# A change to a kernel

A Trainium2 kernel in Tile. Each change is traced through the code before it is run; then its result is given, and at the end why.

## The inputs

From the reference program:

~~~python
D_MODEL = 1024
BATCH = 1
SEQ = 1024
DEPTH = 1
GDN_HEADS = 4
GDN_HEAD_DIM = 128
GDN_WIDTH = GDN_HEADS * GDN_HEAD_DIM
GDN_CONV = 4
GDN_CHUNK = 64
DIL_HEADS = 8
DIL_HEAD_DIM = 64
DIL_WIDTH = DIL_HEADS * DIL_HEAD_DIM
DIL_PATTERNS = ((128, 1), (512, 4), (2048, 16))
BAND_BLOCK = 128
MIX_WIDTH = GDN_WIDTH + DIL_WIDTH
IN_COLS = 3 * GDN_WIDTH + GDN_WIDTH + 2 * GDN_HEADS + 3 * DIL_WIDTH
D_FF = 2816
FFN_CONV = 3
EPS = 1e-6
kernel_name = "hymba_gdn_dilated_convffn"
_drawn_inputs = setup_inputs
def setup_inputs(seed: int = 0) -> dict:
    key = jax.random.key(seed)
    ks = jax.random.split(key, 14)
    f32 = jnp.float32
    x = jax.random.normal(ks[0], (BATCH, SEQ, D_MODEL), f32)
    norm1_w = 1.0 + 0.02 * jax.random.normal(ks[1], (DEPTH, D_MODEL), f32)
    w_in = jax.random.normal(ks[2], (DEPTH, D_MODEL, IN_COLS), f32) * D_MODEL ** -0.5
    conv_qkv_w = jax.random.normal(ks[3], (DEPTH, GDN_CONV, 3 * GDN_WIDTH), f32) * GDN_CONV ** -0.5
    a_log = jnp.log(jax.random.uniform(ks[4], (DEPTH, GDN_HEADS), f32, 1.0, 16.0))
    dt = jnp.exp(jax.random.uniform(ks[5], (DEPTH, GDN_HEADS), f32, math.log(1e-3), math.log(1e-1)))
    dt_bias = dt + jnp.log(-jnp.expm1(-dt))
    gdn_norm_w = 1.0 + 0.02 * jax.random.normal(ks[6], (DEPTH, GDN_HEAD_DIM), f32)
    w_out = jax.random.normal(ks[7], (DEPTH, MIX_WIDTH, D_MODEL), f32) * MIX_WIDTH ** -0.5
    norm2_w = 1.0 + 0.02 * jax.random.normal(ks[8], (DEPTH, D_MODEL), f32)
    w_up = jax.random.normal(ks[9], (DEPTH, D_MODEL, 2 * D_FF), f32) * D_MODEL ** -0.5
    ffn_conv_w = jax.random.normal(ks[10], (DEPTH, FFN_CONV, 2 * D_FF), f32) * FFN_CONV ** -0.5
    w_down = jax.random.normal(ks[11], (DEPTH, D_FF, D_MODEL), f32) * D_FF ** -0.5
    final_norm_w = 1.0 + 0.02 * jax.random.normal(ks[12], (D_MODEL,), f32)
    return {"x": x, "norm1_w": norm1_w, "w_in": w_in, "conv_qkv_w": conv_qkv_w,
            "a_log": a_log, "dt_bias": dt_bias, "gdn_norm_w": gdn_norm_w, "w_out": w_out,
            "norm2_w": norm2_w, "w_up": w_up, "ffn_conv_w": ffn_conv_w, "w_down": w_down,
            "final_norm_w": final_norm_w}
def setup_inputs(seed=0):
    import zlib
    import numpy as np
    out = dict(_drawn_inputs(seed))
    spreads = {}
    factors = {'norm1_w': 3.633, 'gdn_norm_w': 6.476, 'norm2_w': 12.03, 'final_norm_w': 8.342}
    for name, (base, spread) in spreads.items():
        noise = np.random.default_rng([zlib.crc32(name.encode()), seed]).standard_normal(out[name].shape)
        drawn = base * np.exp(spread * noise) if base else spread * noise
        out[name] = __import__('jax').numpy.asarray(drawn.astype(out[name].dtype))
    for name, factor in factors.items():
        out[name] = (out[name] * factor).astype(out[name].dtype)
    return out
~~~

## The kernel

This version passes the check below. Parts that the changes do not touch are left out, as marked.

~~~python
import numpy as np
from contextlib import ExitStack
import concourse.bass as bass
import concourse.tile as tile
from concourse import mybir
F32 = mybir.dt.float32
F32R = mybir.dt.float32r
AF = mybir.ActivationFunctionType
OP = mybir.AluOpType
AX = mybir.AxisListType
PSUM = bass.MemoryType.PSUM
DRAM = bass.MemoryType.DRAM
P = 128
S = 1024
KT = 8
H = 4
NCH = 8
FT = 22
NEG = -1.0e30
APART = 0.5
EPS = 1e-6
SLOTS = {"kT": 2, "kU": 2, "dv": 2, "dw": 2, "kt": 4, "uy": 5, "qa": 4, "ev": 2, "go": 2, "Xa": 7, "Xb": 9}
TURNS = {"kT*": ("kT", "kU"), "dv*": ("dv", "dw"), "X": ("Xa",) * 7 + ("Xb",) * 9}
HTAGS = ("kU", "kU", "dw", "dw", "kt", "kt", "kt", "kt", "uy", "uy", "uy", "uy", "uy", "qa", "qa", "qa", "qa",
         "ev", "ev", "go", "go") + ("Xa",) * 7
R1TAGS = ("kU", "kt", "qa", "uy", "kt", "qa", "uy", "ev", "kU", "dw", "uy")
R2TAGS = ("kt", "kt", "uy", "uy", "qa", "qa", "ev", "go", "go", "dw", "Xa")
PTAGS = ("Xb",) * 9 + ("Xa",) * 2
TOKEN = "pe"
SLACK = 3.0
HOP = 0.5
ASLACK = 1.2
MSLACK = 1.5
MGAP = 0.6
DENSE = ([("k", 3), ("a", 0, 0), ("a", 0, 1)] + [(c, h) for h in range(4) for c in "qv"] + [("a", 0, 2)]
         + [("a", p, i) for p in (1, 2, 3) for i in range(3)] + [("z", h) for h in range(4)])
class Weave:
    def __init__(self):
        self.pe = 0.0
        self.free = {}
        self.ready = {}
        self.made = {}
        self.used = {}
        self.rings = {}
        self.streams = []
        self.done = set()
    def add(self, level, gen):
        self.streams.append([self.pe, level, len(self.streams), gen])
    def slot(self, tile, tag, bufs):
        ring = self.rings.setdefault(tag, [])
        name = tile.tensor.name
        self.ready[name] = self.used.get(ring[-bufs], 0.0) if len(ring) >= bufs else 0.0
        ring.append(name)
        return tile
    def slot_free(self, tag, bufs):
        ring = self.rings.get(tag, [])
        return self.used.get(ring[-bufs], 0.0) - self.pe if len(ring) >= bufs else 0.0
    def account(self, engine, us, outs, ins, lag):
        names = [a.tensor.name for a in outs + ins]
        free = max(self.free.get(engine, 0.0), self.pe)
        t = max([free] + [d.get(n, 0.0) for n in names for d in (self.ready, self.made)]) + us
        self.free[engine] = free + us
        for n in names:
            self.used[n] = max(self.used.get(n, 0.0), t + lag)
        for a in outs:
            self.ready[a.tensor.name] = t + lag
    def product(self, us, out, *ins):
        names = [a.tensor.name for a in ins] + [out.tensor.name]
        self.pe = max([self.pe] + [self.ready.get(n, 0.0) for n in names]) + us
        for n in names:
            self.used[n] = max(self.used.get(n, 0.0), self.pe + 0.25)
        self.made[out.tensor.name] = self.pe + 0.25
    def need(self, *tiles, slack=0.0):
        return max([0.0] + [self.ready.get(t.tensor.name, 0.0) for t in tiles]) - self.pe + slack
    def until(self, name):
        while name not in self.done:
            yield 0.3
    def run(self):
        idle = 0
        while self.streams:
            ready = [s for s in self.streams if s[0] <= self.pe]
            if not ready:
                self.pe = min(s[0] for s in self.streams)
                idle += 1
                assert idle < 4000, [(s[3].__name__, s[0]) for s in self.streams]
                continue
            s = min(ready, key=lambda s: s[1:3])
            before = self.pe
            try:
                s[0] = next(s[3]) + self.pe
            except StopIteration:
                self.streams.remove(s)
            if self.pe != before:
                idle = 0
class Engine:
    def __init__(self, wv, eng, name, fixed, per, lag=0.28):
        self.args = wv, eng, name, fixed, per, lag
    def __getattr__(self, op):
        wv, eng, name, fixed, per, lag = self.args
        def call(*a, **kw):
            aps = [x for x in a + tuple(kw.values()) if hasattr(x, "tensor")]
            acc = [kw["accum_out"]] if "accum_out" in kw else []
            n = float(np.prod(aps[0].shape[1:]))
            us = 0.3 + 0.165 * n if kw.get("op") == OP.pow else fixed + per * n
            wv.account(name, us, aps[:1] + acc, aps[1:], lag)
            return getattr(eng, op)(*a, **kw)
        return call
def hybrid_layer(tc, I, out):
    nc = tc.nc
    wv = Weave()
    ve = Engine(wv, nc.vector, "vector", 0.07, 0.00105)
    ac = Engine(wv, nc.scalar, "scalar", 0.12, 0.00085)
    po_ = Engine(wv, nc.gpsimd, "gpsimd", 0.15, 0.0021)
    sy = Engine(wv, nc.sync, "sync", 0.05, 0.00142, 2.2)
    es = ExitStack()
    cp = es.enter_context(tc.tile_pool(name="cp", bufs=1))
    wp = es.enter_context(tc.tile_pool(name="wp", bufs=1))
    lp = es.enter_context(tc.tile_pool(name="lp", bufs=1))
    sp = es.enter_context(tc.tile_pool(name="sp", bufs=1))
    pp_ = es.enter_context(tc.tile_pool(name="pp", bufs=2, space=PSUM))
    dp = es.enter_context(tc.tile_pool(name="dp", bufs=1, space=DRAM))
    def tile_(pool, shape, dt, name, tag, bufs):
        return wv.slot(pool.tile(list(shape), dt, name=name, tag=tag, bufs=bufs), tag, bufs)
    turns = {}
    def A(name, tag, dt=F32, shape=(P, 1024)):
        if tag in TURNS:
            i = turns[tag] = turns.get(tag, -1) + 1
            tag = TURNS[tag][i % len(TURNS[tag])]
        return tile_(lp, shape, dt, name, tag, SLOTS[tag])
    def X(name, dt=F32R):
        return A(name, "X", dt)
    def const(name, shape, src=None):
        t = cp.tile(list(shape), F32, name=name)
        if src is not None:
            sy.dma_start(t, src)
        return t
    order = mybir.DependencyInfo(mybir.DependencyClass.NoSync, mybir.DependencyReason.DATA)
    def after(inst, anchor, reason="keeps a slot free until it is needed"):
        tc.add_manual_dep(inst.ins, anchor.ins.name, order, reason=reason)
    def mm(dst, lhs, rhs, us, start=True, stop=True, **kw):
        tc.stamp_issue_order_token(nc.tensor.matmul(dst, lhs, rhs, start=start, stop=stop, **kw).ins, TOKEN)
        wv.product(us, dst, lhs, rhs)
    def tp(dst, src):
        tc.stamp_issue_order_token(nc.tensor.transpose(dst, src, ident).ins, TOKEN)
        wv.product(0.11, dst, src)
    def mm3(dst, lhs, rhs, first, last, **kw):
        us = 0.2135 * rhs[0].shape[-1] / 512
        mm(dst, lhs[0], rhs[0], us, first, False, **kw)
        mm(dst, lhs[0], rhs[1], us, False, False, **kw)
        mm(dst, lhs[1], rhs[0], us, False, last, **kw)
    def split(src, hi, lo):
        ac.activation(hi, src, AF.Copy)
        return ve.tensor_tensor(lo, src, hi.bitcast(F32), op=OP.subtract)
    def weight(src, n=1024):
        st = tile_(wp, [P, n], F32, "wst", "wst", 2)
        sy.dma_start(st, src)
        hi = tile_(wp, [P, n], F32R, "whi", "whi", 2)
        lo = tile_(wp, [P, n], F32R, "wlo", "wlo", 2)
        split(st, hi, lo)
        return hi, lo
    def wk(src):
        return [t.rearrange("p (k m) -> p k m", k=KT) for t in weight(src)]
    n1 = const("n1", [P, KT], I["n1"])
    mhalf = const("mhalf", [P, NCH])
    ve.memset(mhalf, -0.5)
    phalf = const("phalf", [P, NCH])
    ve.memset(phalf, 0.5)
    def rsqrt(dst, src, n):
        po_.tensor_tensor(dst, src, mhalf[:, :n], op=OP.pow)
    mixer = dp.tile([8, P, S], F32, name="mixer")
    mdram = dp.tile([H, 32, 1024], F32, name="mdram")
    gdram = dp.tile([NCH * H, P], F32, name="gdram")
    xdram = dp.tile([H, 32, 1024], F32, name="xdram")
    xtdram = dp.tile([H, 32, 1024], F32, name="xtdram")
    apark = dp.tile([4, 3, P, S], F32, name="apark")
    qpark = dp.tile([H, P, S], F32, name="qpark")
    atpark = dp.tile([H, P, S], F32, name="atpark")
    xpark = dp.tile([KT, P, S], F32, name="xpark")
    upark = dp.tile([FT, P, S], F32, name="upark")
    def bank(tag, name="ps"):
        return tile_(pp_, (P, 512), F32, name, tag, 2)
    def next_bank(tag, *tiles, slack=0.0):
        while max(wv.need(*tiles), wv.slot_free(tag, 2)) + slack > 1e-3:
            yield max(wv.need(*tiles), wv.slot_free(tag, 2)) + slack
        return bank(tag)
    def half(i):
        return slice(i * 512, i * 512 + 512)
    def v8(t):
        return t.rearrange("p (c t) -> p c t", c=NCH)
    warm = tile_(sp, [P, P], F32, "warm", "r1", 1)
    ve.memset(warm, 1.0)
    xs, xts = [], []
    acc = A("acc", "go")
    wk0 = []
    def split_x(xt, k, sl):
        hi, lo = xs[k]
        ac.activation(hi[:, sl], xt[:, sl], AF.Copy, scale=n1[:, k:k + 1])
        ve.scalar_tensor_tensor(lo[:, sl], xt[:, sl], n1[:, k:k + 1], hi[:, sl].bitcast(F32), op0=OP.mult,
                                op1=OP.subtract)
    for k in range(KT):
        xt = A("xt", ("kT*", "dv*")[k % 2])
        xts.append(xt)
        if k % 2 == 0:
            wst = tile_(wp, [P, 2, 384], F32, "wst", "wst", 2)
            whi, wlo = [A(nm, "uy", F32R, (P, 2, 384)) if k < 4 else A(nm, "kt", F32R, (P, 2, 384))
                        for nm in ("whi", "wlo")]
            wk0.append((whi, wlo))
        xs.append((X("xhi"), X("xlo")))
        if k == 0:
            sy.dma_start(wst[:, 0, :], I["w0"][0, :, 0])
            for h in range(2):
                sy.dma_start(xt[:, half(h)], I["xT"][:P, half(h)])
            sy.dma_start(wst[:, 1, :], I["w0"][0, :, 1])
            split(wst[:, 0, :], whi[:, 0, :], wlo[:, 0, :])
            for h in range(2):
                split_x(xt, 0, half(h))
            split(wst[:, 1, :], whi[:, 1, :], wlo[:, 1, :])
        else:
            if k % 2 == 0:
                sy.dma_start(wst, I["w0"][k // 2])
            sy.dma_start(xt, I["xT"][k * P:(k + 1) * P, :])
            if k % 2 == 0:
                wlast = split(wst, whi, wlo)
            split_x(xt, k, slice(0, S))
        sq = A("sq", "qa")
        ac.activation(sq, xt, AF.Square)
        if k == 0:
            sq0 = sq
        elif k == 1:
            ve.tensor_tensor(acc, sq0, sq, op=OP.add)
        else:
            inst = ve.tensor_tensor(acc, acc, sq, op=OP.add)
            if k == 6:
                after(inst, first_lo, "the products wait for these weights")
        if k == 4:
            first_lo = wlast
    ident = const("ident", [P, P], I["ident"])
    ones = const("ones", [P, 8])
    ve.memset(ones, 1.0)
    tri = tile_(sp, [P, P], F32, "tri", "r0", 1)
    sy.dma_start(tri, I["tri"])
    sel = const("sel", [P, 8], I["sel"])
    gcw = const("gcw", [P, 12, 4], I["gcw"])
    gnw = const("gnw", [P, 1], I["gnw"])
    alog = const("alog", [P, H], bass.AP(tensor=I["a_log"].tensor, offset=I["a_log"].offset, ap=[[0, P], [1, H]]))
    dtb = const("dtb", [P, H], bass.AP(tensor=I["dt_bias"].tensor, offset=I["dt_bias"].offset, ap=[[0, P], [1, H]]))
    gw2 = const("gw2", [P, 1])
    ve.tensor_scalar(gw2, gnw, 0.5, None, op0=OP.mult)
    wba = tile_(sp, [P, KT, 32], F32, "wba", "t1", 3)
    po_.memset(wba, 0.0)
    sy.dma_start(wba[:, :, :8], I["wba"])
    ve.tensor_tensor(wba[:, :, :8], wba[:, :, :8], n1[:, :, None].to_broadcast([P, KT, 8]), op=OP.mult)
    barow = A("barow", "go")
    wbank = bank("atr", "warm")
    for _ in range(18):
        mm(wbank[:, :P], warm, warm, 0.3)
    pst = [bank(t) for t in ("hf", "asc", "ch") for _ in range(2)]
    def first():
        for k in range(KT):
            w = wk0[k // 2]
            for i in range(6) if k else (0, 2, 4, 1, 3, 5):
                yield wv.need(*xs[k], *w)
                m, h = divmod(i, 2)
                wm = [t[:, k % 2, m * P:(m + 1) * P] for t in w]
                mm3(pst[i], wm, [t[:, half(h)] for t in xs[k]], k == 0, k == KT - 1)
        wv.done.add("first")
    rst = const("rst", [P, NCH])
    rstdB = const("rstdB", [P, S])
    def norms():
        yield wv.need(acc, slack=8.0)
        ssp = yield from next_bank("atr", acc)
        for c in range(NCH):
            mm(ssp[:, c:c + 1], acc[:, c * P:(c + 1) * P], ones[:, :1], 0.215)
            if c % 2:
                yield APART
        ve.tensor_scalar(rst, ssp[:, :NCH], 1.0 / 1024, EPS, op0=OP.mult, op1=OP.add)
        rsqrt(rst, rst, NCH)
        wv.done.add("rst")
        yield wv.need(rst)
        for h in range(2):
            pb = yield from next_bank("atr")
            for c in range(4):
                i = 4 * h + c
                tp(pb[:, c * P:(c + 1) * P], rst[:, i:i + 1].to_broadcast([P, P]))
            ve.tensor_copy(rstdB[:, half(h)], pb)
        wv.done.add("norms")
    beta = sp.tile([P, NCH, H], F32, name="beta")
    gc = sp.tile([P, NCH, H], F32, name="gc")
    ngam = sp.tile([P, NCH, H], F32, name="ngam")
    ngc = sp.tile([P, NCH, H], F32, name="ngc")
    def gates():
        yield wv.need(wba, xts[-1], slack=4.0)
        for h in range(2):
            pt = yield from next_bank("atr", wba, xts[-1])
            for k in range(KT):
                o = 32 * (k % 4)
                mm(pt[o:o + 32], wba[:, k, :], xts[k][:, half(h)], 0.23, k < 4, k >= 4, tile_position=(0, o))
                if k == 3:
                    yield APART
            ac.activation(barow[:, half(h)], pt, AF.Copy)
            yield APART
        yield wv.need(barow, slack=2.0)
        pt = yield from next_bank("atr", barow)
        for c in range(NCH):
            mm(pt[:, c * 8:(c + 1) * 8], barow[:, c * P:(c + 1) * P], sel, 0.215)
            if c % 2:
                yield APART
        yield from wv.until("rst")
        ba = sp.tile([P, NCH, 8], F32, name="ba")
        ve.tensor_tensor(ba, pt[:, :64].rearrange("p (c j) -> p c j", c=NCH),
                                rst[:, :, None].to_broadcast([P, NCH, 8]), op=OP.mult)
        ac.activation(beta, ba[:, :, :H], AF.Exp, scale=-1.0)
        ve.tensor_scalar(beta, beta, 1.0, None, op0=OP.add)
        ve.reciprocal(beta, beta)
        zt = sp.tile([P, NCH, H], F32, name="zt")
        ve.tensor_tensor(zt, ba[:, :, H:], dtb[:, None, :].to_broadcast([P, NCH, H]), op=OP.add)
        az = sp.tile([P, NCH, H], F32, name="az")
        ac.activation(az, zt, AF.Abs)
        ac.activation(az, az, AF.Exp, scale=-1.0)
        ac.activation(az, az, AF.Ln, bias=1.0)
        ve.scalar_tensor_tensor(az, zt, 0.0, az, op0=OP.max, op1=OP.add)
        ea = sp.tile([P, H], F32, name="ea")
        ac.activation(ea, alog, AF.Exp)
        g = sp.tile([P, NCH, H], F32, name="g")
        ve.scalar_tensor_tensor(g, az, -1.0, ea[:, None, :].to_broadcast([P, NCH, H]), op0=OP.mult,
                                       op1=OP.mult)
        pt = yield from next_bank("atr", g)
        g32 = g.rearrange("p c h -> p (c h)")
        mm(pt[:, :NCH * H], tri, g32, 0.215)
        mm(pt[:NCH * H, P:2 * P], g32, tri, 0.215)
        grow = tile_(sp, [NCH * H, P], F32, "grow", "osq", 1)
        ac.activation(grow, pt[:NCH * H, P:2 * P], AF.Copy)
        sy.dma_start(gdram, grow)
        ve.tensor_copy(gc, pt[:, :NCH * H].rearrange("p (c h) -> p c h", c=NCH))
        ve.tensor_scalar(ngc, gc, -1.0, None, op0=OP.mult)
        ac.activation(ngam, gc, AF.Exp)
        ve.tensor_scalar(ngam, ngam, -1.0, None, op0=OP.mult)
        wv.done.add("gates")
    def scaled(pair, name, by_class=False, tag="ev", t=None, hs=(0, 1)):
        if t is None:
            t = A(name, tag)
        for h in hs:
            sl = half(h)
            if by_class:
                ve.tensor_tensor(t[:, sl].rearrange("p (n c u) -> p n u c", n=4, c=4),
                                        pair[h].rearrange("p (n u c) -> p n u c", n=4, c=4),
                                        rstdB[:, sl].rearrange("p (n u c) -> p n u c", n=4, c=4), op=OP.mult)
            else:
                ve.tensor_tensor(t[:, sl], pair[h], rstdB[:, sl], op=OP.mult)
        return t
    klast = []
    kends = {}
    def conv_silu(pair, j, name, tag):
        xr = scaled(pair, "xr") if isinstance(pair, list) else pair
        y = A(name, tag)
        ac.activation(y, xr, AF.Copy, scale=gcw[:, j, 3:4])
        for d in (1, 2, 3):
            inst = ve.scalar_tensor_tensor(y[:, d:], xr[:, :S - d], gcw[:, j, 3 - d:4 - d], y[:, d:],
                                           op0=OP.mult, op1=OP.add)
            if j // 4 == 1 and d == 2 and klast:
                after(inst, klast[-1], "the keys before go first")
        if j // 4 != 1:
            ac.activation(y, y, AF.Silu)
            return y
        th = ac.activation(xr, y, AF.Tanh, scale=0.5)
        klast.append(ve.scalar_tensor_tensor(y, xr, 1.0, y, op0=OP.add, op1=OP.mult))
        kends[j - 4] = th, klast[-1]
        return y
    def silu2(pair, name):
        xr = scaled(pair, "xr")
        y = A(name, "ev")
        ac.activation(y, xr, AF.Tanh, scale=0.5)
        ve.scalar_tensor_tensor(y, y, 1.0, xr, op0=OP.add, op1=OP.mult)
        return y
    def small(name, bufs=2):
        return tile_(sp, (P, NCH), F32, name, name, bufs)
    G = [dict() for _ in range(H)]
    T = {}
    gated = {}
    def first_keys():
        xr = [scaled(pst[2 * h:2 * h + 2], "xr", tag=("ev", "ev", "qa")[h]) for h in range(3)]
        for h in range(3):
            T["k", h] = conv_silu(xr[h], 4 + h, "kT", "kT*")
            wv.add(3, kprep(h))
            yield wv.need(T["k", h])
    def dense():
        yield from wv.until("first")
        yield from wv.until("norms")
        wv.add(2, first_keys())
        nxt = None
        for i, col in enumerate(DENSE):
            kind, h = col[:2]
            if kind == "z":
                yield from wv.until(("o", h))
            w = nxt or wk(I["wi"][i])
            if i + 1 < len(DENSE):
                nxt = wk(I["wi"][i + 1])
            pair = []
            for hh in range(2):
                pt = bank("hf")
                yield wv.need(pt, *w)
                for k in range(KT):
                    mm3(pt, [t[:, k, :] for t in w], [t[:, half(hh)] for t in xs[k]], k == 0, k == KT - 1)
                    yield 0.0
                pair.append(pt)
                if kind == "k":
                    if hh == 0:
                        xr = A("xr", "go")
                    scaled(pair, "xr", t=xr, hs=(hh,))
            if kind == "k":
                T["k", h] = conv_silu(xr, 4 + h, "kT", "kT*")
                wv.add(3, kprep(h))
            elif kind == "q":
                q = conv_silu(pair, h, "qT", "qa")
                wv.add(4, qprep(h, q))
            elif kind == "v":
                v = conv_silu(pair, 8 + h, "vT", "qa")
                wv.add(4, vprep(h, v))
            elif kind == "z":
                og = gated[h] = A("og", "kT*")
                sy.dma_start(og, mixer[h])
                ve.tensor_tensor(og, og, silu2(pair, "zz"), op=OP.mult)
            else:
                sy.dma_start(apark[h, col[2]], scaled(pair, "aqkv", True))
                wv.done.add(col)
        wv.done.add("dense")
    def tokens(src, dst, scale=None, ss=None):
        for hh in range(2):
            pt = yield from next_bank("atr", src)
            for c in range(4):
                i = 4 * hh + c
                tp(pt[:, c * P:(c + 1) * P], src[:, i * P:(i + 1) * P])
            if dst is not None and scale is None:
                ac.activation(dst[:, half(hh)], pt, AF.Copy)
            for c in range(4):
                i = 4 * hh + c
                if scale is not None:
                    ac.activation(dst[:, i * P:(i + 1) * P], pt[:, c * P:(c + 1) * P], AF.Copy,
                                         scale=scale[:, i:i + 1])
                if ss is not None:
                    sq = tile_(sp, [P, P], F32, "sq", "osq", 1)
                    ac.activation(sq, pt[:, c * P:(c + 1) * P], AF.Square, accum_out=ss[:, i:i + 1])
        return dst
    def kprep(h):
        d = G[h]
        kT = T["k", h]
        yield from wv.until("gates")
        yield wv.need(gc)
        dec = A("dec", ("dv", "dw")[h % 2])
        gend = small("gend")
        gel = small("gel")
        rows = gdram.rearrange("(c h) t -> h c t", h=H)[h]
        sy.dma_start(v8(dec), bass.AP(tensor=rows.tensor, offset=rows.offset, ap=[[0, P]] + list(rows.ap)))
        late = "the rows may come later than the keys"
        after(ve.tensor_copy(gel, v8(dec)[:, :, P - 1]), kends[h][1], late)
        for c in range(NCH):
            inst = ac.activation(v8(dec)[:, c, :], v8(dec)[:, c, :], AF.Identity, bias=ngc[:, c, h:h + 1])
            after(inst, kends[h][0], late)
        po_.affine_select(v8(dec), v8(dec), pattern=[[0, NCH], [1, P]], compare_op=OP.is_ge, fill=NEG,
                                base=0, channel_multiplier=-1)
        ve.tensor_tensor(gend, gel, gc[:, :, h], op=OP.subtract)
        ac.activation(dec, dec, AF.Exp)
        eg = small("eg")
        ac.activation(eg, gend, AF.Exp)
        ge = small("ge", 4)
        ac.activation(ge, gel, AF.Exp)
        yield wv.need(kT, slack=SLACK)
        ssk = small("ssk")
        d["ktok"] = yield from tokens(kT, A("ktok", "kt"), None, ssk)
        ve.tensor_scalar(ssk, ssk, 4.0 * EPS, None, op0=OP.add)
        nk = small("nk", 4)
        po_.tensor_tensor(nk, ssk, phalf, op=OP.pow)
        bp = small("bp", 4)
        ve.reciprocal(bp, ssk)
        ve.tensor_tensor(bp, bp, beta[:, :, h], op=OP.mult)
        ke = small("ke", 4)
        ve.tensor_tensor(ke, bp, eg, op=OP.mult)
        um = A("um", "uy", shape=(P, NCH, P))
        for c0 in range(0, NCH, 4):
            pt = yield from next_bank("atr")
            for c in range(4):
                cs = slice((c0 + c) * P, (c0 + c + 1) * P)
                mm(pt[:, c * P:(c + 1) * P], kT[:, cs], kT[:, cs], 0.215)
            for c in range(4):
                i = c0 + c
                ve.scalar_tensor_tensor(um[:, i, :], pt[:, c * P:(c + 1) * P], bp[:, i:i + 1],
                                               dec[:, i * P:(i + 1) * P], op0=OP.mult, op1=OP.mult)
        md = mdram[h].rearrange("(c r) (j i) -> r j c i", r=4, j=32)
        for r in range(4):
            b = slice(32 * r, 32 * r + 32)
            sy.dma_start(md[r], um[b, :, b])
        d.update(kT=kT, dec=dec, ge=ge, nk=nk, bp=bp, ke=ke, um=um)
        wv.done.add(("k", h))
        if all(("k", i) in wv.done for i in range(H)):
            forward_sub()
    def qprep(h, qT):
        d = G[h]
        yield from wv.until(("k", h))
        yield wv.need(qT, slack=SLACK)
        ssq = small("ssq")
        yield from tokens(qT, None, None, ssq)
        ve.tensor_scalar(ssq, ssq, 128.0, 128.0 * EPS, op0=OP.mult, op1=OP.add)
        rq = small("rq", 4)
        rsqrt(rq, ssq, NCH)
        at = A("at", "qa", shape=(P, NCH, P))
        for c0 in range(0, NCH, 4):
            pt = yield from next_bank("atr")
            for c in range(4):
                cs = slice((c0 + c) * P, (c0 + c + 1) * P)
                mm(pt[:, c * P:(c + 1) * P], d["kT"][:, cs], qT[:, cs], 0.215)
            for c in range(4):
                i = c0 + c
                ve.scalar_tensor_tensor(at[:, i, :], pt[:, c * P:(c + 1) * P], d["bp"][:, i:i + 1],
                                               d["dec"][:, i * P:(i + 1) * P], op0=OP.mult, op1=OP.mult)
        sy.dma_start(atpark[h], at.rearrange("p c t -> p (c t)"))
        gq = small("gq", 4)
        ve.scalar_tensor_tensor(gq, ngam[:, :, h], -1.0, rq, op0=OP.mult, op1=OP.mult)
        sy.dma_start(qpark[h], qT)
        d.update(rq=rq, gq=gq)
        wv.done.add(("q", h))
    def vprep(h, vT):
        yield from wv.until(("q", h))
        yield wv.need(vT, slack=SLACK)
        G[h]["vtok"] = yield from tokens(vT, A("vtok", ("dv", "dw")[h % 2]), G[h]["nk"])
        wv.done.add(("v", h))
    def forward_sub():
        mt_t = A("mt", "go")
        sy.dma_start(mt_t, mdram.rearrange("h p f -> (h p) f"))
        mt = mt_t.rearrange("p (j i) -> p j i", j=32)
        xi_t = A("xi", "go")
        xi = xi_t.rearrange("p (i c) -> p i c", i=32)
        tmp = tile_(sp, [P, 256], F32, "tmp", "t1", 3)
        po_.memset(xi, 0.0)
        po_.affine_select(xi, xi, pattern=[[1, 32], [-1, 32]], compare_op=OP.not_equal, fill=1.0, base=0,
                                channel_multiplier=0)
        for j in range(31):
            ni, ncol = 31 - j, j + 1
            tv = tmp[:, :ni * ncol].rearrange("p (i c) -> p i c", i=ni)
            ve.tensor_tensor(tv, mt[:, j, j + 1:, None].to_broadcast([P, ni, ncol]),
                                    xi[:, j, None, :ncol].to_broadcast([P, ni, ncol]), op=OP.mult)
            ve.tensor_tensor(xi[:, j + 1:, :ncol], xi[:, j + 1:, :ncol], tv, op=OP.subtract)
        ve.tensor_copy(mt, xi.rearrange("p i c -> p c i"))
        sy.dma_start(xtdram.rearrange("h p f -> (h p) f"), mt_t)
        anchor = sy.dma_start(xdram.rearrange("h p f -> (h p) f"), xi_t)
        for p in range(2):
            wv.add(2, merge(p, anchor))
    mlast = [0.0]
    def apart():
        while wv.pe < mlast[0] + MGAP:
            yield mlast[0] + MGAP - wv.pe
    def merge(pair, anchor):
        tag = ("asc", "ch")[pair]
        yield wv.need(xdram)
        hs2 = (2 * pair, 2 * pair + 1)
        yts = [G[h].pop("um") for h in hs2]
        x64 = A("x64", "go", shape=(P, 2, NCH, 64))
        after(po_.memset(x64, 0.0), anchor)
        xd = xdram[2 * pair:2 * pair + 2].rearrange("h (c r) (i j) -> r i (h c) j", r=4, i=32)
        for r in range(4):
            b, o = slice(32 * r, 32 * r + 32), 32 * (r % 2)
            sy.dma_start(x64[b, :, :, o:o + 32].rearrange("p h c j -> p (h c) j"), xd[r])
        for e in range(2):
            xtd = xtdram[hs2[e]].rearrange("(c r) (j i) -> r j c i", r=4, j=32)
            for r in range(4):
                b = slice(32 * r, 32 * r + 32)
                sy.dma_start(yts[e][b, :, b], xtd[r])
        halves = [(slice(64 * p, 64 * p + 32), slice(64 * p + 32, 64 * p + 64)) for p in range(2)]
        w1p = bank(tag)
        yield wv.need(w1p, x64, *yts, slack=18.0)
        w1v = w1p.rearrange("p (h c j) -> p h c j", h=2, c=NCH)
        w1 = tile_(sp, [P, 2, NCH, 32], F32, "w1", "t2", 2)
        for e in range(2):
            yield from apart()
            for c in range(NCH):
                for a, b in halves:
                    mm(w1v[b, e, c, :], yts[e][a, c, b], x64[a, e, c, 0:32], 0.03)
            mlast[0] = wv.pe
        for b, op in ((halves[0][1], True), (halves[1][1], False)):
            if op:
                ac.activation(w1[b], w1v[b], AF.Copy)
            else:
                ve.tensor_copy(w1[b], w1v[b])
        y1p = bank(tag)
        yield wv.need(y1p, w1, slack=MSLACK)
        y1v = y1p.rearrange("p (h c j) -> p h c j", h=2, c=NCH)
        for e in range(2):
            yield from apart()
            for c in range(NCH):
                for a, b in halves:
                    mm(y1v[a, e, c, :], w1[b, e, c, :], yts[e][b, c, b], 0.03)
                b = halves[0][1]
                mm(y1v[b, e, c, :], yts[e][b, c, b], w1[b, e, c, :], 0.03)
            mlast[0] = wv.pe
        for a, b in halves:
            for e in range(2):
                ac.activation(yts[e][a, :, b], y1v[a, e], AF.Copy, scale=-1.0)
        ve.tensor_scalar(x64[32:64, :, :, 0:32], y1v[32:64], -1.0, None, op0=OP.mult)
        lo, up = slice(0, 64), slice(64, 128)
        w2p = [bank(tag) for _ in range(2)]
        yield wv.need(*w2p, x64, *yts, slack=MSLACK)
        w2 = []
        for e in range(2):
            yield from apart()
            w2v = w2p[e].rearrange("p (c j) -> p c j", c=NCH)
            for c in range(NCH):
                mm(w2v[up, c, :], yts[e][lo, c, up], x64[lo, e, c, :], 0.11)
            mlast[0] = wv.pe
            w2.append(tile_(sp, [P, NCH, 64], F32, "w2", "t2", 2))
            if e == 0:
                ac.activation(w2[e][up], w2v[up], AF.Copy)
            else:
                ve.tensor_copy(w2[e][up], w2v[up])
        for e in range(2):
            y2p = bank(tag)
            yield wv.need(y2p, w2[e], slack=MSLACK)
            yield from apart()
            y2v = y2p.rearrange("p (c j) -> p c j", c=NCH)
# ... lines 618 to 626 left out
    def chain_load(h, s):
        t = A("qat", "go" if s == 1 and h < 2 else "qa", shape=(P, 2, 512))
        sy.dma_start(t[:, 0, :], qpark[h][:, half(s)])
        sy.dma_start(t[:, 1, :], atpark[h][:, half(s)])
        return t
    ct = []
    def chain(h):
# ... lines 634 to 646 left out
        for c in range(NCH):
# ... lines 648 to 659 left out
            else:
                yield wv.need(ps, st, slack=HOP)
                mm(ps[:, 0:P], kT[:, cs], st, 0.215)
                r = tile_(sp, [P, P], F32, "r", "r" + tg, 1)
                ve.scalar_tensor_tensor(r, ps[:, 0:P], ngam[:, c, h:h + 1], vtok[:, cs], op0=OP.mult, op1=OP.add)
                yield wv.need(r, slack=HOP)
            mm(ps[:, P:2 * P], yt[:, c, :], r, 0.215)
            w = tile_(sp, [P, P], F32, "w", "w" + tg, 1)
# ... lines 668 to 671 left out
            if c < NCH - 1:
                yield wv.need(wke, slack=HOP)
                mm(ps[:, 2 * P:3 * P], ktok[:, cs], wke, 0.215)
                sn = sts[:, c % 2, :]
                if c == 0:
                    ve.tensor_copy(sn, ps[:, 2 * P:3 * P])
                else:
                    ve.scalar_tensor_tensor(sn, st, ge[:, c:c + 1], ps[:, 2 * P:3 * P], op0=OP.mult, op1=OP.add)
            yield wv.need(w, qa, slack=HOP)
            po = yield from next_bank("atr")
            if c:
                mm(po[:, P:2 * P], qT, st, 0.215)
# ... lines 684 to 694 left out
        rsqrt(ms, ms, NCH)
        po_.tensor_tensor(v8(vtok), v8(vtok), ms[:, :, None].to_broadcast([P, NCH, P]), op=OP.mult)
        wv.add(1, finish(h, vtok))
    def finish(h, osb):
        for hh in range(2):
            pt = yield from next_bank("atr", osb)
            for c in range(4):
                i = 4 * hh + c
                tp(pt[:, c * P:(c + 1) * P], osb[:, i * P:(i + 1) * P])
            ot = tile_(sp, [P, 512], F32, "ot", "t2", 2)
            ac.activation(ot, pt, AF.Copy, scale=gw2)
            sy.dma_start(mixer[h][:, half(hh)], ot)
        wv.done.add(("o", h))
    def by_block(t):
        return t.rearrange("p (n c u) -> p n c u", n=NCH, c=4)
    def att_load(pi):
        qT, kT, vT = [A(nm, "uy") for nm in ("qT", "kT", "vT")]
        for i, t in ((2, vT), (0, qT), (1, kT)):
            sy.dma_start(t, apark[pi, i])
        return qT, kT, vT
    def att_values(vT):
        vn, vc = A("vn", "kt"), A("vc", "kt")
        for hh in range(2):
            pt = yield from next_bank("atr", vT, slack=ASLACK * (hh == 0))
            for c in range(4):
                i = 4 * hh + c
# ... lines 721 to 727 left out
    HALVES = (slice(0, 64), slice(64, 128))
    def attention():
# ... lines 730 to 737 left out
        def mask(n):
            i, o, step, w, m = {0: (0, 128, 352, 128, 2), 1: (1, 0, 128, 128, 3), 2: (1, 384, 128, 128, 3),
                                3: (0, 608, 128, 128, 3)}.get(n, (0, 0, 480 - 32 * n, 256, 2))
            t = mks[i]
            return bass.AP(tensor=t.tensor, offset=t.offset + o, ap=[t.ap[0], [step, m], [1, w]]), m
        def scores(it):
# ... lines 744 to 760 left out
            for e in range(2):
                ve.tensor_tensor_reduce(out=sm[:, e, :wd].rearrange("p (a b) -> p a b", a=m),
                                        in0=pss[e][:, :wd].rearrange("p (a b) -> p a b", a=m), in1=mv, scale=-0.125,
                                        scalar=-NEG, op0=OP.add, op1=OP.min, accum_out=mn[:, e:e + 1])
            for e in range(2):
                ac.activation(sm[:, e, :wd], sm[:, e, :wd], AF.Exp, bias=mn[:, e:e + 1], scale=-1.0,
                              accum_out=den[:, e:e + 1])
            ve.reciprocal(den, den)
# ... lines 769 to 771 left out
        def turn(it):
            sm, wd, n1_ = it["sm"], it["wd"], it["n1"]
            it["pt"] = []
            for e in range(2):
                pt = tile_(sp, [P, 256], F32, "pt", "t1", 3)
                it["pt"].append(pt)
                pp = bank("atr")
                yield wv.need(pp, sm)
                for i in range(wd // P):
                    tp(pp[:, i * P:(i + 1) * P], sm[:, e, i * P:(i + 1) * P])
                ve.tensor_copy(pt[:, :n1_], pp[:, :n1_])
                ac.activation(it["pb"][e][:, it["u"]].rearrange("p b t -> p (b t)"), pp[:, n1_:wd], AF.Copy)
        def values(it):
            u = it["u"]
            yield wv.need(it["po"], *it["pt"])
            for i in range(it["n1"] // P):
                for e, er in enumerate(HALVES):
                    mm(it["po"][er, u * P:(u + 1) * P], v8(it["vn"])[:, it["k0"] // P + i, er],
                       it["pt"][e][:, i * P:(i + 1) * P], 0.12, u == 0 and i == 0, False, skip_group_check=True)
        def merge_classes(g):
            vcv = g["vc"].rearrange("p (c b d) -> p c b d", c=4, b=2)
            po, nb = g["po"], g["nb"]
            yield wv.need(*g["pb"])
            for c in range(4):
                for b in range(nb):
                    for e in range(2):
                        er = slice(64 * e, 64 * e + 64)
                        mm(po[er].rearrange("p (u t) -> p u t", u=4)[:, :, 32 * c:32 * c + 32],
                           vcv[:, c, b, er], g["pb"][e][:, :, b, 32 * c:32 * c + 32], 0.14,
                           False, c == 3 and b == nb - 1, skip_group_check=True)
        def give(g):
            po, hh = g["po"], g["hh"]
            oT = tile_(sp, [P, 512], F32, "oT", "t2", 2)
            ve.tensor_copy(oT.rearrange("p (n u c) -> p n c u", n=4, c=4),
                           po.rearrange("p (n c u) -> p n c u", n=4, c=4))
            if g["pi"] < 3 or hh == 0:
                sy.dma_start(mixer[4 + g["pi"]][:, half(hh)], oT)
            else:
                last["oT"] = oT
            if hh == 1:
                wv.done.add(("o", 4 + g["pi"]))
# ... lines 813 to 847 left out
    MORDER = (0, 4, 1, 5, 2, 6, 3, 7)
    def load_residual(m):
        x1[m] = A("x1", "kT")
        sy.dma_start(x1[m], I["xT"][m * P:(m + 1) * P, :])
# ... lines 852 to 907 left out
    B = {n: [None] * 4 for n in ("B11", "B21", "B22", "T1", "T2", "T3", "T4")}
    hcount = [0]
    def block(name, tag):
        t = A(name, tag, F32R, (P, 2, 512))
        return t[:, 0, :], t[:, 1, :]
    def hblock(name, i):
        b = B[name][i] = block(name, HTAGS[hcount[0]])
        hcount[0] += 1
        return b
    def split_block(b, src):
        ac.activation(b[0], src, AF.Copy)
        ve.tensor_tensor(b[1], src, b[0].bitcast(F32), op=OP.subtract)
    def residual(m):
# ... lines 921 to 940 left out
        for h in range(2):
            sl = half(h)
            sq = tile_(sp, [P, 512], F32, "sq2", "t2", 2)
            ac.activation(rstdB[:, sl] if m == 0 else sq, x1[m][:, sl], AF.Square)
            if m:
                ve.tensor_tensor(rstdB[:, sl], rstdB[:, sl], sq, op=OP.add)
    def rms2_power():
        ps = bank("atr")
        for c in range(NCH):
            mm(ps[:, c:c + 1], rstdB[:, c * P:(c + 1) * P], ones[:, :1], 0.215)
        rs = sp.tile([P, NCH], F32, name="rs")
        ve.tensor_scalar(rs, ps[:, :NCH], 1.0 / 1024, EPS, op0=OP.mult, op1=OP.add)
        rsqrt(rs, rs, NCH)
        return rs
    def rms2_spread(rs):
        for h in range(2):
            pb = bank("atr")
            for c in range(4):
                tp(pb[:, c * P:(c + 1) * P], rs[:, 4 * h + c:4 * h + c + 1].to_broadcast([P, P]))
            ve.tensor_copy(rstdB[:, half(h)], pb)
    W = {}
    raws = {}
    def load_up(n):
        raws[n] = []
        for gu in range(2):
            t = tile_(wp, [P, 1024], F32, "wst", "wst" if gu == 0 or n == 0 else "whi", 2)
            sy.dma_start(t, I["wu"][n, gu])
            raws[n].append(t)
# ... lines 969 to 995 left out
    def up_first():
        load_up(0)
        up_weights(0, ("A11", "S1"))
    PRODUCTS = {"P1": ("A11", "B11"), "P2": ("A12", "B21"), "P3": ("S4", "B22"), "P4": ("A22", "T4"),
                "P5": ("S1", "T1"), "P6": ("S2", "T2"), "P7": ("S3", "T3")}
    def up_product(n, name, pt, first=True, last=True, ks=range(4)):
        wn, hn = PRODUCTS[name]
        w = W[n][wn]
        for k in ks:
            yield wv.need(pt, w[0], w[1], *B[hn][k][:2])
            mm3(pt, [t[:, k * P:(k + 1) * P] for t in w[:2]], B[hn][k][:2], first and k == 0, last and k == 3,
                skip_group_check=True)
    def up(n, before):
# ... lines 1009 to 1031 left out
        else:
            pd = yield from next_bank("hf")
            yield from up_product(n, "P2", pd)
        u3 = tile_(sp, [P, 512], F32, "u3", "t2", 2)
# ... lines 1036 to 1040 left out
        def rest():
            yield from up_product(n, "P3", pc, False)
            ve.tensor_tensor(xg[:, half(1)], u2, pc, op=OP.add)
            del W[n]
            up_tail(n, xg, xu)
        ve.tensor_tensor(xu, xu, rstdB, op=OP.mult)
        last["rest"] = rest
    def up_tail(n, xg, xu):
        ys = []
        for gu, xr in ((1, xu), (0, xg)):
            j = gu * FT + n
            if gu == 0:
                ve.tensor_tensor(xr, xr, rstdB, op=OP.mult)
            y = A("y", "dv")
            ac.activation(y, xr, AF.Copy, scale=fcw[:, j, 2:3])
# ... lines 1056 to 1063 left out
    UORDER = ("A11", "S1", "S2", "S3", "A12", "S4", "A22")
# ... lines 1065 to 1079 left out
    HT = FT // 2
# ... lines 1081 to 1084 left out
    LAST = 5
    def raw_tile(name, tag, src, n=2):
        t = tile_(wp, [P, n, 512], F32, name, tag, 2)
        sy.dma_start(t, src)
        return t
    def wd_rows(j, mg):
        v = I["wd"].rearrange("(e j p) c -> j p e c", e=2, p=P)
        return v[j, :, :, mg * 512:mg * 512 + 512]
    def acts(name, tag, j, hh):
        t = A(name, tag, shape=(P, 2, 512))
        sy.dma_start(t, upark.rearrange("(e j) p t -> j p e t", e=2)[j, :, :, half(hh)])
        return t
    def split_pair(src):
        hi, lo = [], []
        for d in (hi, lo):
            d.append(A("pr", PTAGS[pcount[0] % len(PTAGS)], F32R, (P, 2, 512)))
            pcount[0] += 1
        split_block((hi[0], lo[0]), src)
        return [(hi[0][:, i, :], lo[0][:, i, :]) for i in range(2)]
    def split_one(src, tag=None):
        if tag is None:
            tag = PTAGS[pcount[0] % len(PTAGS)]
            pcount[0] += 1
        t = A("pr", tag, F32R, (P, 2, 512))
        b = t[:, 0, :], t[:, 1, :]
        split_block(b, src)
        return b
# ... lines 1112 to 1142 left out
    def load_x1(mg, hh):
        for m in range(4 * mg, 4 * mg + 4):
            if not hh:
                x1h[m] = A("x1h", ("kT", "kT", "dv", "dv", "Xa", "Xa", "Xa", "Xa")[m])
            sy.dma_start(x1h[m][:, half(hh)], xpark[m][:, half(hh)])
    def down(pd, i, op, sl, first, last_):
        (whi, wlo), (hhi, hlo) = op
        c = slice(i * P, (i + 1) * P)
        mm3(pd[:, sl], (whi[:, c], wlo[:, c]), (hhi[:, sl], hlo[:, sl]), first, last_, skip_group_check=True)
    def part(m, hh, sl):
        return slice(512 * hh + sl.start, 512 * hh + sl.stop)
    def add_to(pd, m, hh, sl):
        x = x1h[m][:, part(m, hh, sl)]
        ve.tensor_tensor(x, x, pd[:, sl], op=OP.add)
    def complete(m, hh, sl):
        sp_ = part(m, hh, sl)
        x = x1h[m][:, sp_]
        sq = tile_(sp, [P, 512], F32, "sq3", "t2", 2)
        ac.activation(sq[:, sl] if m else rstdB[:, sp_], x, AF.Square)
        if m:
            ve.tensor_tensor(rstdB[:, sp_], rstdB[:, sp_], sq[:, sl], op=OP.add)
    def final_norm(hh, sl, tags, between=None):
        n_ = (sl.stop - sl.start) // P
        ss = bank(tags[0])
        for c in range(n_):
            o = 512 * hh + sl.start + c * P
            mm(ss[:, c:c + 1], rstdB[:, o:o + P], ones[:, :1], 0.215)
        rs = tile_(sp, [P, 4], F32, "rs3", "rs3", 2)
        ve.tensor_scalar(rs[:, :n_], ss[:, :n_], 1.0 / 1024, EPS, op0=OP.mult, op1=OP.add)
# ... lines 1172 to 1181 left out
    STEPS = [(s_, j) for s_ in range(4) for j in range(HT)]
    XLOADS = {6: (0, 0), 12: (1, 0), 14: (0, 1), 16: (1, 1)}
    ADDS = (((0, 0), (0, 0)), ((0, 1), (1, 1)), ((1, 1), (0, 1)))
    def mlp_down():
        yield from wv.until("up")
        whole = slice(0, 512)
        pa = [bank(t, "dw") for t in ("asc", "atr") for _ in range(2)]
        pb = [bank(t, "dw") for t in ("hf", "ch") for _ in range(2)]
        def down_step(stage, j):
# ... lines 1191 to 1213 left out
        def last_product(i, sl):
            for j in range(HT - LAST, HT):
                down(pa[i], i, ops[3, j][0], sl, False, j == HT - 1)
            add_to(pa[i], 4 + i, 0, sl)
            complete(4 + i, 0, sl)
# ... lines 1219 to 1239 left out
def host_inputs(inputs):
    f = {k: np.asarray(v) for k, v in inputs.items()}
    w = f["w_in"][0]
    base = {"q": 0, "k": 512, "v": 1024, "z": 1536}
    cols = [(2056, 2568, 3080)[c[2]] + 128 * c[1] if c[0] == "a" else base[c[0]] + 128 * c[1] for c in DENSE]
    def tile_of(c):
        return w[:, c:c + 128].reshape(8, 128, 128).transpose(1, 0, 2).reshape(128, 1024)
# ... lines 1247 to 1253 left out
    d = tq[:, None] + 128 - tk[None, :]
    p1 = np.where((d >= 0) & (d <= 128), 0.0, NEG)
    d = u32[:, None] + 224 - np.arange(352)[None, :]
    mult = ((d >= 0) & (d <= 128)).astype(int) + ((d >= 0) & (d % 4 == 0)).astype(int)
    win = np.choose(mult, [NEG, 0.0, 8.0 * np.log(2.0)])
    pad = np.zeros((128, 256))
    mk = [np.concatenate([p1, win, p1, win[:, 128:256], pad[:, :32]], axis=1),
# ... lines 1261 to 1281 left out
def kernel(**inputs):
    import concourse.bacc as bacc
    from concourse.bass_utils import run_bass_kernel_spmd
    arrays = host_inputs(inputs)
    nc = bacc.Bacc("TRN2", target_bir_lowering=False, num_devices=1)
    I = {n: nc.dram_tensor(f"in_{n}", a.shape, mybir.dt.from_np(a.dtype), kind="ExternalInput").ap()
         for n, a in arrays.items()}
    out = nc.dram_tensor("out_xT", (1024, S), F32, kind="ExternalOutput").ap()
    with tile.TileContext(nc, schedule_with_timeline_sim=True) as tc:
        hybrid_layer(tc, I, out)
    r = run_bass_kernel_spmd(nc, [{f"in_{n}": a for n, a in arrays.items()}], core_ids=[0])
    return np.ascontiguousarray(r.results[0]["out_xT"].T).reshape(1, S, 1024)
~~~

## The check

Each version is built for the chip and then run in the instruction-level simulator with its race detector on. The run must end, and the outputs must be finite and agree with the reference within bounds. A version can fail by a data race, a semaphore race, a deadlock, NaN or inf, wrong values, a read of memory that it has not written, or a refusal by the build. The simulator fills memory that was never written with NaN and refuses most reads of bytes that still belong to an earlier tile. Tile gives a tile its slot at its first write; tiles of one tag take their slots in the order in which the code first writes them, while other ready work may be reordered; a deadlock over slots is found when the kernel is built.

## Change 1, to the kernel above

~~~diff
--- before.py
+++ after.py
@@ -18,6 +18,7 @@
 FT = 22
 NEG = -1.0e30
 APART = 0.5
+KSLACK = 3.0
 EPS = 1e-6
 SLOTS = {"kT": 2, "kU": 2, "dv": 2, "dw": 2, "kt": 4, "uy": 5, "qa": 4, "ev": 2, "go": 2, "Xa": 7, "Xb": 9}
 TURNS = {"kT*": ("kT", "kU"), "dv*": ("dv", "dw"), "X": ("Xa",) * 7 + ("Xb",) * 9}
@@ -278,6 +279,8 @@
         wv.done.add("rst")
         yield wv.need(rst)
         for h in range(2):
+            if h:
+                yield wv.need(rstdB, slack=0.3)
             pb = yield from next_bank("atr")
             for c in range(4):
                 i = 4 * h + c
@@ -295,10 +298,8 @@
             for k in range(KT):
                 o = 32 * (k % 4)
                 mm(pt[o:o + 32], wba[:, k, :], xts[k][:, half(h)], 0.23, k < 4, k >= 4, tile_position=(0, o))
-                if k == 3:
-                    yield APART
             ac.activation(barow[:, half(h)], pt, AF.Copy)
-            yield APART
+            yield 2 * APART
         yield wv.need(barow, slack=2.0)
         pt = yield from next_bank("atr", barow)
         for c in range(NCH):
@@ -454,12 +455,11 @@
         late = "the rows may come later than the keys"
         after(ve.tensor_copy(gel, v8(dec)[:, :, P - 1]), kends[h][1], late)
         for c in range(NCH):
-            inst = ac.activation(v8(dec)[:, c, :], v8(dec)[:, c, :], AF.Identity, bias=ngc[:, c, h:h + 1])
+            inst = ac.activation(v8(dec)[:, c, :], v8(dec)[:, c, :], AF.Exp, bias=ngc[:, c, h:h + 1])
             after(inst, kends[h][0], late)
-        po_.affine_select(v8(dec), v8(dec), pattern=[[0, NCH], [1, P]], compare_op=OP.is_ge, fill=NEG,
+        po_.affine_select(v8(dec), v8(dec), pattern=[[0, NCH], [1, P]], compare_op=OP.is_ge, fill=0.0,
                                 base=0, channel_multiplier=-1)
         ve.tensor_tensor(gend, gel, gc[:, :, h], op=OP.subtract)
-        ac.activation(dec, dec, AF.Exp)
         eg = small("eg")
         ac.activation(eg, gend, AF.Exp)
         ge = small("ge", 4)
@@ -477,7 +477,7 @@
         ve.tensor_tensor(ke, bp, eg, op=OP.mult)
         um = A("um", "uy", shape=(P, NCH, P))
         for c0 in range(0, NCH, 4):
-            pt = yield from next_bank("atr")
+            pt = yield from next_bank("atr", slack=KSLACK)
             for c in range(4):
                 cs = slice((c0 + c) * P, (c0 + c + 1) * P)
                 mm(pt[:, c * P:(c + 1) * P], kT[:, cs], kT[:, cs], 0.215)
~~~

### Trace

1. The diff, hunk by hunk.
- Hunk 1: adds the constant `KSLACK = 3.0`.
- Hunk 2, `norms`: adds `yield wv.need(rstdB, slack=0.3)` before the second `next_bank("atr")`. It touches the emission order only.
- Hunk 3, `gates`: drops the `yield APART` at `k == 3` and makes the yield after the `barow` copy `2 * APART`. It touches the order of products into an "atr" bank.
- Hunk 4, `kprep`: the per-chunk activation on `dec` becomes `AF.Exp` with `bias=ngc[:, c, h:h + 1]`, the `affine_select` fill becomes `0.0`, and the whole-tile `ac.activation(dec, dec, AF.Exp)` is removed. It touches `dec` (tags "dv"/"dw", shape [128, 1024], viewed by `v8` as [128, 8, 128]).
- Hunk 5, `kprep`: `next_bank("atr")` becomes `next_bank("atr", slack=KSLACK)`.

2. Hunk 5: does the loop in `next_bank` end with slack 3.0 and no tiles?
The condition is `max(wv.need(*tiles), wv.slot_free(tag, 2)) + slack > 1e-3`.
With no tiles, `need` returns `max([0.0] + []) - self.pe + 0.0`, which is `-pe`.
`slot_free` returns `used[ring[-2]] - pe` once the ring holds two names, and 0.0 before that.
The "atr" ring by the time of `kprep`: `wbank` (1), `ssp` and two `pb` in `norms`, four banks in `gates`, two in `tokens`. It holds far more than two names, so the constant 0.0 branch, which would loop for ever with a positive slack, is not taken.
Both terms therefore fall as `pe` rises. Example: `used = 100`, `pe = 99` gives 1 + 3 = 4, the stream sleeps until `pe = 103`, then −3 + 3 = 0, which is not above 1e-3, and the bank is taken.
If other streams take "atr" banks meanwhile, `ring[-2]` moves and the wait repeats. Those streams are finite, and `run` sets `self.pe = min(s[0] ...)` when none is ready. The loop ends.

3. Can the `assert idle < 4000` fire? `idle` is reset whenever a stream advances `pe` with a product. A sleep of about 3 units, polled by `until` at 0.3, adds some ten to a few dozen idle steps. That is far below 4000.

4. Can the later emission cause a slot deadlock? `um = A("um", "uy")` is now created up to 3 units before its first write, and `Weave` orders emission only. Other streams may first-write tiles of "uy" in that gap: `att_load` uses "uy" with 5 slots, of which the four `um` hold four. The start of `attention` is among the lines left out, so this order cannot be settled from the printed code. It stays a possible build-time deadlock, not a shown one.

5. Hunk 2: `rstdB` at `h == 1` has `ready` set by `ve.tensor_copy(rstdB[:, half(0)], pb)`. The yield is finite and happens once. No bank is held across it, because `pb` of half 0 has its reader already emitted. `wv.done.add("norms")` still follows both halves, so `scaled` reads a fully written `rstdB`.

6. Hunk 3: the eight products now run with no yield between them. For k = 0..3, `o` = 0, 32, 64, 96 with start set. For k = 4..7 the same quadrants are written with start clear and stop set. The Trainium skill, "PSUM — Partial Sum Buffer", states that a first matmul clears bits only over the bank and the quadrants that it writes, so the four groups are independent. All use row tile 0 (`tile_position=(0, o)`), so the warning about different row tiles on one bank does not apply. The flags and addresses are unchanged, and fewer foreign products lie between them. The removed block held a yield only, no instruction and no wait.

7. Hunk 4: what `dec` holds. `g = -az * ea`, with `az` a softplus (positive) and `ea = exp(a_log)` in [1, 16], so `g < 0`. `mm(pt[:, :NCH * H], tri, g32)` gives `gc`, a cumulative sum over the 128 tokens of a chunk; the contents of `tri` are left out, but `gel = v8(dec)[:, :, P - 1]`, `gend = gel - gc` and `ngam = -exp(gc)` fit a running sum whose last entry is the total. The broadcast DMA puts `gc[t]` in column t of every partition. The bias adds `ngc[p] = -gc[p]`. So element (p, c, t) is `gc[t] - gc[p]`.

8. The mask: `pattern=[[0, NCH], [1, P]]`, `channel_multiplier=-1`, `is_ge` keeps elements with `t - p >= 0`. There the difference is a sum of negative terms, at most 0, and its exponential lies in [0, 1]. For `t < p` the difference is the sum of `|g|` over tokens t+1..p, which is positive. Before the change these were replaced by `NEG` ahead of the `Exp`. After it, the `Exp` runs on them first.

9. How large is that argument? fp32 `exp` overflows above about 88.7.
`zt = ba[:, :, H:] + dtb`. `ba` is the normalised row times `n1` times a column of `w_in` with variance 1/1024; `norm1_w` is scaled by 3.633, so its spread is about 3.63.
`dt_bias` is the inverse softplus of dt in [0.001, 0.1], so it lies between −6.9 and −2.25.
Mean softplus for spread 3.63: at bias −2.25, the positive part averages 3.63·(0.329 − 0.62·0.268) ≈ 0.59, plus smoothing, about 0.7. At −4.6 it is 3.63·(0.178 − 1.27·0.102) ≈ 0.18, about 0.25 with smoothing. At −6.9 it is 3.63·(0.0656 − 1.9·0.0287) ≈ 0.04, about 0.06.
Over 127 tokens the sums are about 89, 32 and 8. Times `ea` at a middle value of 8: about 710, 255 and 64.
For a typical head, element (p = 127, t = 0) has an argument near 250. Staying below 88.7 in all 4 heads and all 8 chunks would need every head to have both a small `ea` and a very low bias, which is very improbable. So the `Exp` activation overflows in the lower corner of `dec`.

10. What follows from the overflow? The Trainium skill, "ScalarE: Activation LUTs", gives +Inf for +Inf input and speaks of clamping out-of-range inputs to a maximum; it does not say what finite arguments above 88.7 give in the simulator. A plain fp32 exponential gives inf, written to SBUF by this instruction. The following `affine_select` is a select, not a product: it replaces exactly the `t < p` elements by 0.0, the same value that `exp(NEG)` gave. Later readers (`um`, `at`) thus see finite, unchanged values. `gel` is copied from column 127 before the activations, and Tile orders that read ahead of the in-place write. The inf exists only between the activation's output and the select's input.

11. Weighing. The overflow of step 9 occurs on every schedule, in `kprep(0)` or the first head with a large decay. The final output would be right if an intermediate inf were tolerated, which leaves a real chance of a pass. The check counts inf on the way as a failure, and an activation result holding inf is such a case. The slot deadlock of step 4 is only possible and rests on unseen lines. The forecast is a failure by inf at the `AF.Exp` activation on `dec`.

Verdict before the run: it produces NaN or inf (chance of passing: 27 in 100).

### Result

The version produced NaN or inf.

~~~text
NonfiniteError: dt.float32@dec_503_set:[[1024, 128], [1, 128]]_acted has 1689 nonfinite elements, 10.308837890625%
~~~

## Trying a fix

Step 9 found this fault. The message's 1689 nonfinite elements are 10.3% of one 128 by 128 chunk of `dec`, written by the new `AF.Exp`. The repair must mask `t < p` before that exponential, keeping one fused `Exp` per chunk.

~~~diff
--- before.py
+++ after.py
@@ -455,9 +455,9 @@
         late = "the rows may come later than the keys"
         after(ve.tensor_copy(gel, v8(dec)[:, :, P - 1]), kends[h][1], late)
+        po_.affine_select(v8(dec), v8(dec), pattern=[[0, NCH], [1, P]], compare_op=OP.is_ge, fill=NEG,
+                                base=0, channel_multiplier=-1)
         for c in range(NCH):
             inst = ac.activation(v8(dec)[:, c, :], v8(dec)[:, c, :], AF.Exp, bias=ngc[:, c, h:h + 1])
             after(inst, kends[h][0], late)
-        po_.affine_select(v8(dec), v8(dec), pattern=[[0, NCH], [1, P]], compare_op=OP.is_ge, fill=0.0,
-                                base=0, channel_multiplier=-1)
         ve.tensor_tensor(gend, gel, gc[:, :, h], op=OP.subtract)
         eg = small("eg")
~~~

The select now fills `t < p` with `NEG`; adding the finite `ngc` leaves about -1e30, whose exponential is 0. Kept arguments are at most 0. Column `P - 1` is never masked, and `gel` is copied before the select. No tile or byte is added. The select may now run earlier than the keys' activations, which the data allow. The changed yields could still expose a slot deadlock or another order fault, so some risk remains. Chance of passing: 85 in 100.

The patched version passed the check.

The pass confirms that masking first removes the overflow; the patched version was not run on a chip. It cures the fault and keeps the fused `Exp`, but every chunk's activation now waits for the select. "must mask `t < p` before" is too strong: capping the arguments at 0 and keeping `fill=0.0` would also do. "may now run earlier than the keys' activations" is false: the select waits for the `gel` copy, ordered after `kends[h][1]`. The yield hunks were not tested alone.

## Why change 1 failed

The rule comes from the message: a non-finite activation result stops the run, even if a later instruction overwrites it. In the original kernel the select with `fill=NEG` ran before `ac.activation(dec, dec, AF.Exp)`, so no large positive argument reached the exponential.

By the code, the `fill=0.0` select would overwrite every element with `t < p` before `um` and `at` read them, so likely only the checker objects; not run on a chip.

The trace in hindsight. One clause of step 9 is too strong: it says that staying below 88.7 needs both a small `ea` and a very low bias, yet its own sums give 64 for the lowest bias at a middle `ea` of 8, and 32 times an `ea` of 2 is also 64. Either can keep the mean argument below the limit; the conclusion for a typical head stands. Steps 7 to 9 decided it and hold apart from that clause. Step 7 rested on the left-out contents of `tri`; the count in the message, below the 8128 elements of a chunk with `t < p`, fits its reading. The smoothing terms in step 9 were estimates. The doubt of steps 10 and 11, whether an inf that is later overwritten is tolerated, is settled: the simulator stops at the activation. The slot deadlock of step 4 rested on left-out lines; the failing version was built and reached the simulator, and the patched version, with the same `KSLACK` wait, passed, so it did not occur. The bound "up to 3 units" in step 4 is too tight: the wait for a bank comes on top of the slack, and by step 2 it repeats when other streams take "atr" banks.

To carry over. When a change moves a mask from before an `Exp` to after it, bound the argument in the masked region with the scaled inputs. The simulator stops on an inf in the activation's result even where a later select overwrites it.
